# Decoder block with two attention branches, gated merge and convolutional feed-forward

A Trainium2 kernel in Tile, and a series of changes to it. Each change is traced through the code, then its result is given.

The kernel runs one decoder block over 256 tokens, held as two tiles of 128. `load` brings each weight chunk in by DMA and splits it into a rounded part and a remainder, and three matmuls per product accumulate in tiles of tag `bank`, which has eight PSUM slots. For each branch `scores` writes query-by-key products, `softmax` adds `mask3` or `bias` and normalises along the keys, `turn` transposes the result through the PE, and `values` multiplies by `V`. Gates are computed between these steps, two output projections and the convolutional feed-forward follow, and `down` adds the residual and stores each piece. Tile orders the engines by the tile accesses, `after` adds ordering edges, and a tile holds its slot from its first write until its last accessor is done.

## The inputs

The reference program's inputs, by name, type and shape:

~~~text
x: float32 [1, 256, 1024]
attn_norm_g: float32 [1, 1024]
w_in: float32 [1, 1024, 5128]
b_forget: float32 [1, 8]
b_gate: float32 [1, 2, 1024]
moba_q_norm_g: float32 [1, 64]
moba_k_norm_g: float32 [1, 64]
fox_q_norm_g: float32 [1, 64]
fox_k_norm_g: float32 [1, 64]
w_branch_moba: float32 [1, 512, 1024]
w_branch_fox: float32 [1, 512, 1024]
w_out: float32 [1, 1024, 1024]
ffn_norm_g: float32 [1, 1024]
w_ffn_up: float32 [1, 1024, 5632]
ffn_conv_w: float32 [1, 3, 2816]
ffn_conv_b: float32 [1, 2816]
w_ffn_down: float32 [1, 2816, 1024]
~~~

## The kernel

This version passes the check below.

~~~python
from contextlib import ExitStack
import numpy as np
import concourse.bass as bass
import concourse.tile as tile
from concourse import mybir
from concourse._compat import with_exitstack
F32 = mybir.dt.float32
F32R = mybir.dt.float32r
BF16 = mybir.dt.bfloat16
AF = mybir.ActivationFunctionType
ALU = mybir.AluOpType
AX = mybir.AxisListType
PSUM = bass.MemoryType.PSUM
DRAM = bass.MemoryType.DRAM
P = 128
S = 256
NT = 2
D = 1024
KT = D // P
HD = 64
NH = 8
W4 = 512
DFF = 2816
NF = DFF // P
EPS = 1e-6
BIG = 1e30
HALF = 8
RB, HB, AHEAD = 3, 6, 5
NWARM = 9
SOON = 45
GAPS = (160, 96)
HX = S + 8
HEADW = HX + 2 * W4
C_G2, C_BG, C_CW, C_CB, C_QG, C_BF, C_GR = 0, 8, 24, 90, 112, 116, 124
C_END = 156
@with_exitstack
def decoder_block(ctx, tc, a, out):
    nc = tc.nc
    sb = ctx.enter_context(tc.tile_pool(name="sb", bufs=1))
    ps = ctx.enter_context(tc.tile_pool(name="ps", bufs=1, space=PSUM))
    dr = ctx.enter_context(tc.tile_pool(name="dr", bufs=1, space=DRAM))
    ctx.enter_context(tc.manual_schedule(engines={mybir.EngineType.PE}))
    def T(shape, tag, bufs=1, dt=F32):
        return sb.tile(shape, dt, tag=tag, bufs=bufs, name=tag)
    def bank():
        return ps.tile([P, 512], F32, tag="bank", bufs=8, name="bank")
    def gap(tag, n):
        nc.gpsimd.memset(T([P, n // 4], tag), 0.0)
    def T16(n, tag, dt=F32R):
        t = T([P, n * S + 64], tag, 1, dt)
        return t[:, 4:4 + n * S].rearrange("p (k t) -> p k t", k=n)
    gap("gap0", GAPS[0])
    for tag in ("whi", "wlo"):
        T([P, 1088], tag, HB, F32R)
    gap("gap1", GAPS[1])
    for tag in ("xh", "xl", "oh", "ol"):
        T16(KT, tag)
    for tag in ("qT", "kT", "aT"):
        T16(4, tag)
    nc.scalar.preload_act_table_set("natural_log_exp_and_others")
    chunks = [("qkv", m, h) for m in range(4) for h in range(2)]
    chunks += [("wg", c) for c in range(KT)]
    chunks += [("wb", c) for c in range(4)]
    chunks += [("wo", c) for c in range(4)]
    for j in range(NF // 2):
        chunks += [("wu", 2 * j), ("wu", 2 * j + 1)]
        if j > 0:
            chunks.append(("wd", j - 1))
    chunks.append(("wd", NF // 2 - 1))
    units = [(("head", k), 0) for k in range(KT)] + [(c, h) for c in chunks for h in range(2)]
    pos = {u: i for i, u in enumerate(units)}
    split = {}
    loads = {}
    rs_done = []
    state = {"next": 0, "raw": None}
    def after(i, j):
        tc.add_manual_dep(i.ins, j.ins.name, mybir.DependencyInfo(mybir.DependencyClass.NoSync, mybir.DependencyReason.DATA), reason="order")
    def load(upto):
        while state["next"] <= min(upto, len(units) - 1):
            c, h = units[state["next"]]
            if c[0] == "head":
                k = c[1]
                if k < 2:
                    raw = gates[:, 4 * k:4 * k + 4].rearrange("p a b t -> p (a b t)")
                    for s0, s1 in ((0, HX + W4), (HX + W4, HEADW)):
                        loads[c] = nc.sync.dma_start(raw[:, s0:s1], a["head"][k][:, s0:s1])
                    x, g, raw = raw[:, 0:S], raw[:, S:S + 1], raw[:, HX:HEADW]
                    nc.gpsimd.tensor_copy(xT[:, k], x)
                else:
                    if k % 2 == 0:
                        state["raw"] = T([P, 2048], "raw", RB)
                    raw = state["raw"][:, k % 2 * 1024:(k % 2 + 1) * 1024]
                    x, g = xT[:, k], g1[:, k:k + 1]
                    nc.sync.dma_start(x, a["head"][k][:, 0:S])
                    loads[c] = nc.sync.dma_start(raw, a["head"][k][:, HX:HEADW])
                xlo = split_x(k, x, g)
                at, n = 44, 2 if k < 2 else 1
            else:
                at, n = 44 if c[0] == "qkv" else 0, 1
                if h == 0:
                    src = a[c[0]]
                    for j in c[1:]:
                        src = src[j]
                    state["raw"] = T([P, 2048], "raw", RB)
                    loads[c] = nc.sync.dma_start(state["raw"], src)
                raw = state["raw"][:, h * 1024:(h + 1) * 1024]
            hi = T([P, 1088], "whi", HB, F32R)[:, at:at + 1024]
            lo = T([P, 1088], "wlo", HB, F32R)[:, at:at + 1024]
            w = 1024 // n
            for j in range(n):
                s = slice(j * w, (j + 1) * w)
                i = nc.scalar.activation(hi[:, s], raw[:, s], AF.Copy)
                d = nc.vector.tensor_tensor(lo[:, s], raw[:, s], hi[:, s].bitcast(F32), op=ALU.subtract)
                if (c, h) == (("qkv", 0, 1), 0):
                    after(i, rs_done[0])
                    after(d, rs_done[1])
                if c[0] == "head" and j == 0:
                    after(d, xlo)
            if c[0] == "head":
                square_x(k, x, i)
            split[c, h] = (hi, lo)
            state["next"] += 1
    def use(c, h):
        load(min(pos[c, h] + AHEAD, KT + 1) if c[0] == "head" else pos[c, h] + AHEAD)
        return split.pop((c, h))
    gates = T([P, KT, 2, S], "gates")
    sm = T([P, C_END], "sm")
    g1 = T([P, KT], "g1")
    nc.scalar.dma_start(g1, a["g1"])
    def col(c, n=1):
        return sm[:, c:c + n]
    xT = T([P, KT, S], "xT")
    xh = T16(KT, "xh")
    xl = T16(KT, "xl")
    xss = T([P, 2, S], "xss")
    xsq = []
    def split_x(k, x, g):
        if k < 2:
            nc.vector.tensor_scalar_mul(xh[:, k], x, g)
        else:
            nc.scalar.activation(xh[:, k], x, AF.Copy, scale=g)
        return nc.vector.scalar_tensor_tensor(xl[:, k], x, g, xh[:, k].bitcast(F32), op0=ALU.mult, op1=ALU.subtract)
    def square_x(k, x, i):
        sq = T([P, 512], "sq", 2)[:, 0:S]
        after(nc.scalar.activation(sq, x, AF.Square), i)
        if k == 1:
            nc.gpsimd.tensor_tensor(xss[:, 1], xsq[0], sq, op=ALU.add)
        elif k > 1:
            nc.gpsimd.tensor_tensor(xss[:, k % 2], xss[:, (k + 1) % 2], sq, op=ALU.add)
        xsq.append(sq)
    warm = nc.const_aps.tensor(1.0, (P, 512), BF16)
    wp = bank()
    for j in range(NWARM):
        nc.tensor.matmul(wp, warm[:, 0:P], warm, start=True, stop=True)
    load(5)
    ones1 = T([P, 1], "ones1")
    nc.vector.memset(ones1, 1.0)
    cst = T([P, 840], "cst")
    ident = cst[:, 0:128]
    tri = cst[:, 128:256]
    ones = cst[:, 256:384]
    mask3 = cst[:, 384:768]
    cos2 = cst[:, 768:832].rearrange("p (t c) -> p t c", t=NT)
    sel = cst[:, 832:840]
    wfr = T([P, KT, NH], "wfr")
    wfg = T([P, KT, 32], "wfg")
    nc.gpsimd.memset(wfg, 0.0)
    gq = T([P, 2], "gq")
    def tables():
        for t, n in ((sm, "smalls"), (cst, "consts"), (wfr, "wf")):
            after(nc.sync.dma_start(t, a[n]), loads["head", KT - 1])
        nc.vector.tensor_scalar_mul(gq, sm[:, C_QG:C_QG + 4:2], -HD ** -0.5)
        nc.vector.tensor_tensor(wfg[:, :, 0:NH], wfr, g1[:, :, None].to_broadcast([P, KT, NH]), op=ALU.mult)
    def rsqrt_mean(dst, ss, n, shape, tag, bufs=2):
        w = T([P, 3] + shape, tag, bufs)
        v, y, t = w[:, 0], w[:, 1], w[:, 2]
        nc.vector.tensor_scalar(v, ss, 1.0 / n, EPS, op0=ALU.mult, op1=ALU.add)
        i = nc.scalar.activation(t, v, AF.Ln), nc.scalar.activation(y, t, AF.Exp, scale=-0.5)
        nc.vector.scalar_tensor_tensor(t, v, -0.5, y, op0=ALU.mult, op1=ALU.mult)
        nc.vector.tensor_tensor(t, t, y, op=ALU.mult)
        d = nc.vector.scalar_tensor_tensor(dst, t, 1.5, y, op0=ALU.add, op1=ALU.mult)
        return i + (d,)
    rs = T([P, NT], "rs")
    rope = []
    def norm1():
        ssp = bank()
        for t in range(NT):
            nc.tensor.matmul(ssp[:, t:t + 1], xss[:, 1, t * P:(t + 1) * P], ones1, start=True, stop=True)
        rs_done.extend(rsqrt_mean(rs, ssp[:, 0:NT], D, [NT], "rsv")[1:])
        for i in range(2):
            gr = sm[:, C_GR + 16 * i:C_GR + 16 * (i + 1)][:, None, :].to_broadcast([P, NT, 16])
            rc = T([P, NT, 16], f"rc{i}")
            rsn = T([P, NT, 16], f"rsn{i}")
            nc.vector.tensor_tensor(rc, cos2[:, :, 0:16], gr, op=ALU.mult)
            nc.vector.tensor_tensor(rsn, cos2[:, :, 16:32], gr, op=ALU.mult)
            rope.append((rc, rsn))
    V = T([P, NT, 2 * W4], "V")
    def project_qk(k, pts):
        wh, wl = use(("head", k), 0)
        for m, pt in enumerate(pts):
            rh, rl = wh[:, m * W4:(m + 1) * W4], wl[:, m * W4:(m + 1) * W4]
            for i, (lhs, rhs) in enumerate(((xh, rh), (xl, rh), (xh, rl))):
                for t in range(NT):
                    nc.tensor.matmul(pt[t], lhs[:, k, t * P:(t + 1) * P], rhs, start=(k == 0 and i == 0), stop=(k == KT - 1 and i == 2))
    def project(m, pt, h):
        for hh in range(2):
            wh, wl = use(("qkv", m - 2, h), hh)
            for k2 in range(2):
                k = 4 * h + 2 * hh + k2
                rh, rl = wh[:, k2 * 512:(k2 + 1) * 512], wl[:, k2 * 512:(k2 + 1) * 512]
                for i, (lhs, rhs) in enumerate(((xh, rh), (xl, rh), (xh, rl))):
                    for t in range(NT):
                        nc.tensor.matmul(pt[t], lhs[:, k, t * P:(t + 1) * P], rhs, start=(k == 0 and i == 0), stop=(k == KT - 1 and i == 2))
    def finish_v(pt, m):
        for t in range(NT):
            nc.scalar.activation(V[:, t, m * W4:(m + 1) * W4], pt[t], AF.Copy, scale=rs[:, t:t + 1])
    def finish_qk(br, pts):
        n = len(pts)
        ss = T([P, 2, NT, NH], "ss", 2)[:, 0:n]
        for m, (isk, pt) in enumerate(pts):
            for t in range(NT):
                sq = T([P, W4], "sq", 2)
                nc.scalar.activation(sq, pt[t], AF.Square, scale=rs[:, t:t + 1])
                nc.vector.tensor_reduce(ss[:, m, t], sq.rearrange("p (h d) -> p h d", h=NH), axis=AX.X, op=ALU.add)
        f = T([P, 2, NT, NH], "qf", 2)[:, 0:n]
        rsqrt_mean(f.rearrange("p m t h -> p (m t h)"), ss.rearrange("p m t h -> p (m t h)"), HD, [n * NT * NH], "qfv")
        nc.vector.tensor_tensor(f, f, rs[:, None, :, None].to_broadcast([P, n, NT, NH]), op=ALU.mult)
        qns = []
        for m, (isk, pt) in enumerate(pts):
            qn = T([P, NT, NH, HD], "qn", 2)
            qns.append(qn)
            for t in range(NT):
                nc.vector.tensor_tensor(qn[:, t], pt[t].rearrange("p (h d) -> p h d", h=NH),
                                        f[:, m, t, :, None].to_broadcast([P, NH, HD]), op=ALU.mult)
            if br == 0:
                rc, rsn = rope[isk]
                p1 = T([P, NT, NH, 16], "p1", 1)
                p2 = T([P, NT, NH, 16], "p2", 1)
                x16 = qn[:, :, :, 0:16]
                nc.vector.tensor_tensor(p1, x16, rc[:, :, None, :].to_broadcast([P, NT, NH, 16]), op=ALU.mult)
                nc.vector.tensor_tensor(p2, x16, rsn[:, :, None, :].to_broadcast([P, NT, NH, 16]), op=ALU.mult)
                nc.vector.tensor_tensor(qn[:, :, :, 0:8], p1[:, :, :, 0:8], p2[:, :, :, 8:16], op=ALU.add)
                nc.vector.tensor_tensor(qn[:, :, :, 8:16], p1[:, :, :, 8:16], p2[:, :, :, 0:8], op=ALU.add)
        return qns
    qT = T16(4, "qT", F32)
    kT = T16(4, "kT", F32)
    halves = (slice(0, HD), slice(HD, P))
    def turn_qk(qn, br, isk):
        g = col(C_QG + 2 * br + 1) if isk else gq[:, br:br + 1]
        tp = banks()
        for t in range(NT):
            for b in range(4):
                for h, r in enumerate(halves):
                    src = qn[r, t, 2 * b:2 * b + 2].rearrange("p h d -> p (h d)")
                    nc.tensor.transpose(tp[h][:, (4 * t + b) * HD:(4 * t + b + 1) * HD], src, ident[r, r])
        dst = (kT if isk else qT).rearrange("p b (t h c) -> p h t b c", t=NT, h=2)
        for h in range(2):
            src = tp[h].rearrange("p (t b c) -> p t b c", t=NT, b=4)
            nc.scalar.activation(dst[:, h], src, AF.Copy, scale=g)
    rsB = T([P, S], "rsB")
    bias = T([P, NH, 384], "bias")
    cc = T([P, NT, NH], "cc")
    fg = {}
    def forget_a():
        fp = bank()
        for k in range(KT):
            r = slice(32 * (k % 4), 32 * (k % 4 + 1))
            nc.tensor.matmul(fp[r, :S], wfg[:, k], xT[:, k], start=(k < 4), stop=(k >= 4))
        rp = fp[:, S:]
        for t in range(NT):
            nc.tensor.matmul(rp[:, t * P:(t + 1) * P], rs[:, t:t + 1].to_broadcast([P, P]), ident, start=True, stop=True)
        fs = gates[:, 0, 0]
        nc.vector.tensor_copy(fs, fp[:, :S])
        nc.vector.tensor_copy(rsB, rp)
        fg["fs"] = fs
    def row(i):
        return gates[:NH, i // 2, i % 2]
    def forget_b():
        ft = bank()[:NH, 0:S]
        nc.tensor.matmul(ft, sel, fg["fs"], start=True, stop=True)
        nc.vector.tensor_tensor(row(1), ft, rsB[:NH], op=ALU.mult)
    def forget_chain():
        bf = col(C_BF)[:NH]
        z, az, e, u, l, d, r = (row(i) for i in range(1, 8))
        nc.scalar.activation(az, z, AF.Abs, bias=bf)
        nc.scalar.activation(e, az, AF.Exp, scale=-1.0)
        nc.vector.tensor_scalar_add(u, e, 1.0)
        nc.scalar.activation(l, u, AF.Ln)
        nc.scalar.activation(r, l, AF.Exp, scale=-1.0)
        nc.vector.scalar_tensor_tensor(d, u, -1.0, e, op0=ALU.add, op1=ALU.subtract)
        nc.gpsimd.tensor_tensor(d, d, r, op=ALU.mult)
        nc.gpsimd.tensor_tensor(l, l, d, op=ALU.subtract)
        nc.vector.tensor_scalar(z, z, bf, 0.0, op0=ALU.add, op1=ALU.min)
        nc.gpsimd.tensor_tensor(z, z, l, op=ALU.subtract)
        cT = T([NH, S], "cT")
        nc.vector.tensor_tensor_scan(cT, nc.const_aps.tensor(1.0, (NH, S), F32), z, 0.0, ALU.mult, ALU.add)
        cd = dr.tile([NH, S], F32, name="cd")
        nc.gpsimd.dma_start(cd, cT)
        cB = gates[:, 4:].rearrange("p a b t -> p (a b) t")
        nc.gpsimd.dma_start(cB, bass.AP(tensor=cd.tensor, offset=cd.offset, ap=[[0, P], [S, NH], [1, S]]))
        fg.update(cT=cT, cB=cB)
    def forget_c():
        cp = bank()[:, 0:16]
        for t in range(NT):
            nc.tensor.transpose(cp[:, t * NH:(t + 1) * NH], fg["cT"][:, t * P:(t + 1) * P], ident[:NH, :NH])
        nc.vector.tensor_copy(cc, cp.rearrange("p (t h) -> p t h", t=NT))
    def forget_bias():
        for j, (kb, t) in enumerate([(0, 0), (0, 1), (1, 1)]):
            dst = bias[:, :, j * P:(j + 1) * P]
            nc.vector.tensor_tensor(dst, fg["cB"][:, :, kb * P:(kb + 1) * P], cc[:, t, :, None].to_broadcast([P, NH, P]), op=ALU.subtract)
            if j != 1:
                nc.vector.tensor_tensor(dst, dst, mask3[:, None, 0:128].to_broadcast([P, NH, P]), op=ALU.add)
    oh = T16(KT, "oh")
    ol = T16(KT, "ol")
    probs = {}
    last_exp = []
    def scores(br, pairs):
        if len(pairs) == 2:
            sps = [banks() for _ in pairs]
            at = [((0, 0), (0, P)), ((1, 0), (1, P))]
        else:
            sps = [banks() for _ in range(3)]
            at = [((0, 0), (0, P)), ((0, 3 * P), (1, 0)), ((2, 0), (1, S)), ((2, P), (2, S))]
        def piece(n, t, j):
            b, o = at[n][t]
            return sps[b][j][:, o:o + (t + 1) * P]
        for t in range(NT):
            ts, us = slice(t * P, (t + 1) * P), slice(0, (t + 1) * P)
            for n, pair in enumerate(pairs):
                for j, r in enumerate(halves):
                    nc.tensor.matmul(piece(n, t, j), qT[r, pair, ts], kT[r, pair, us], start=True, stop=True)
        for n, pair in enumerate(pairs):
            softmax(br, pair, [[piece(n, t, j) for t in range(NT)] for j in range(2)])
    def softmax(br, pair, sps):
        s = T([P, 2, 384], "s", 4)
        nm = T([P, 2, 2], "nm", 4)
        l = T([P, 2, 2], "l", 4)
        for j in range(2):
            h = 2 * pair + j
            sp = sps[j]
            for i, c in enumerate((slice(0, 128), slice(128, 384))):
                nc.vector.tensor_tensor_reduce(s[:, j, c], sp[i], mask3[:, c] if br == 0 else bias[:, h, c],
                                               scale=1.0, scalar=3e38, op0=ALU.add, op1=ALU.min, accum_out=nm[:, j, i:i + 1])
            for i, c in enumerate((slice(0, 128), slice(128, 384))):
                last_exp[:] = [nc.scalar.activation(s[:, j, c], s[:, j, c], AF.Exp, scale=-1.0, bias=nm[:, j, i:i + 1], accum_out=l[:, j, i:i + 1])]
        r = T([P, 2, 2], "r", 4)
        nc.vector.reciprocal(r, l)
        for j in range(2):
            for i, c in enumerate((slice(0, 128), slice(128, 384))):
                nc.vector.tensor_scalar_mul(s[:, j, c], s[:, j, c], r[:, j, i:i + 1])
        probs[br, pair] = s
    def turn(br):
        pT = T([P, 4, 2, 384], "pT")
        tps = [banks() for _ in range(3)]
        for g in range(24):
            pair, j, b = g // 6, g // 3 % 2, g % 3
            s = probs[br, pair]
            for h, r in enumerate(halves):
                nc.tensor.transpose(tps[g // 8][h][:, g % 8 * HD:(g % 8 + 1) * HD], s[r, j, b * P:(b + 1) * P], ident[r, r])
        dst = pT.rearrange("p q j (b h c) -> p h (q j b) c", b=3, h=2)
        for i in range(3):
            for h in range(2):
                nc.scalar.activation(dst[:, h, 8 * i:8 * i + 8], tps[i][h].rearrange("p (g c) -> p g c", g=8), AF.Copy)
        for pair in range(4):
            probs[br, pair] = pT[:, pair]
    def values(br):
        for pp in range(2):
            op = bank()
            for i, c in enumerate((slice(0, 256), slice(256, 384))):
                for q in range(2):
                    pair = 2 * pp + q
                    for j, r in enumerate(halves):
                        vc = br * W4 + (2 * pair + j) * HD
                        nc.tensor.matmul(op[r, q * S + i * P:(q + 1) * S], V[:, i, vc:vc + HD], probs[br, pair][:, j, c],
                                         start=(i == 0 and q == 0), stop=(i == 1 and q == 1))
            b = slice(4 * br + 2 * pp, 4 * br + 2 * pp + 2)
            o2 = op.rearrange("p (b t) -> p b t", b=2)
            nc.scalar.activation(oh[:, b], o2, AF.Copy)
            nc.vector.tensor_tensor(ol[:, b], o2, oh[:, b].bitcast(F32), op=ALU.subtract)
    def twin(kind, c, dst, mh, ml, late=False, between=None):
        for h in range(2):
            wh, wl = use((kind, c), h)
            turns = [(i, k4) for k4 in range(4) for i in range(2)] if late and h else [(i, k4) for i in range(2) for k4 in range(4)]
            for i, k4 in turns:
                o = dst[:, i * S:(i + 1) * S]
                k = 4 * h + k4
                w = slice(k4 * 256 + i * P, k4 * 256 + (i + 1) * P)
                nc.tensor.matmul(o, wh[:, w], mh[:, k], start=(k == 0 and i == 0), stop=False)
                nc.tensor.matmul(o, wh[:, w], ml[:, k], start=False, stop=False)
                nc.tensor.matmul(o, wl[:, w], mh[:, k], start=False, stop=(k == KT - 1 and i == 1))
            if h == 0 and between:
                between()
    def gate(c):
        gp = bank()
        twin("wg", c, gp, xh, xl)
        nc.vector.tensor_tensor(gates[:, c], gp.rearrange("p (b t) -> p b t", b=2), rsB[:, None, :].to_broadcast([P, 2, S]), op=ALU.mult)
    def gate_sigmoid(c):
        for br in range(2):
            i = nc.scalar.activation(gates[:, c, br], gates[:, c, br], AF.Sigmoid, bias=col(C_BG + br * KT + c))
            after(i, last_exp[0])
        return i
    def soon():
        return tc.high_priority(offset=SOON)
    def banks():
        return [bank() for _ in range(NT)]
    pq, pk, pv = banks(), banks(), banks()
    for k in range(KT):
        project_qk(k, (pq, pk))
        if k == 2:
            tables()
    with soon():
        norm1()
        qn, kn = finish_qk(0, ((0, pq), (1, pk)))
    project(2, pv, 0)
    project(2, pv, 1)
    finish_v(pv, 0)
    pq, pk, pv = banks(), banks(), banks()
    project(3, pq, 0)
    project(3, pq, 1)
    turn_qk(qn, 0, 0)
    with soon():
        forget_a()
    turn_qk(kn, 0, 1)
    with soon():
        qn, = finish_qk(1, ((0, pq),))
    project(4, pk, 0)
    with soon():
        forget_b()
        scores(0, (0, 1))
    forget_chain()
    project(4, pk, 1)
    with soon():
        kn, = finish_qk(1, ((1, pk),))
        scores(0, (2, 3))
    project(5, pv, 0)
    project(5, pv, 1)
    finish_v(pv, 1)
    gate(0)
    with soon():
        forget_c()
        forget_bias()
    turn(0)
    gate(1)
    values(0)
    turn_qk(qn, 1, 0)
    turn_qk(kn, 1, 1)
    gate(2)
    with soon():
        scores(1, (0, 1, 2, 3))
    gate(3)
    gate(4)
    gate(5)
    gate(6)
    turn(1)
    gate(7)
    values(1)
    sig = [gate_sigmoid(c) for c in range(KT)]
    tables = [nc.scalar.preload_act_table_set("natural_log_exp_and_others")]
    for i in sig:
        after(tables[0], i)
    mh = T16(KT, "xh")
    ml = T16(KT, "xl")
    for c in range(4):
        bp = banks()
        for br in range(2):
            wh, wl = use(("wb", c), br)
            for j in range(2):
                o = bp[j][:, br * S:(br + 1) * S]
                for k in range(4):
                    w = slice(k * 256 + j * P, k * 256 + (j + 1) * P)
                    nc.tensor.matmul(o, wh[:, w], oh[:, 4 * br + k], start=(k == 0), stop=False)
                    nc.tensor.matmul(o, wh[:, w], ol[:, 4 * br + k], start=False, stop=False)
                    nc.tensor.matmul(o, wl[:, w], oh[:, 4 * br + k], start=False, stop=(k == 3))
        for j in range(2):
            b = 2 * c + j
            m2 = T([P, 2, S], "sq", 2)
            nc.vector.tensor_tensor(m2, bp[j].rearrange("p (b t) -> p b t", b=2), gates[:, b], op=ALU.mult)
            nc.vector.tensor_tensor(m2[:, 0], m2[:, 0], m2[:, 1], op=ALU.add)
            nc.scalar.activation(mh[:, b], m2[:, 0], AF.Copy)
            nc.vector.tensor_tensor(ml[:, b], m2[:, 0], mh[:, b].bitcast(F32), op=ALU.subtract)
    hh = T16(KT, "oh")
    hl = T16(KT, "ol")
    acc = [bank() for _ in range(4)]
    x1 = xT
    sqs = T([P, S], "sqs")
    for c in range(4):
        for h in range(2):
            wh, wl = use(("wo", c), h)
            j = 2 * (c % 2) + h
            for i in range(2):
                o = acc[j][:, i * S:(i + 1) * S]
                for k4 in range(4):
                    k = 4 * (c // 2) + k4
                    w = slice(k4 * 256 + i * P, k4 * 256 + (i + 1) * P)
                    nc.tensor.matmul(o, wh[:, w], mh[:, k], start=(k == 0 and i == 0), stop=False)
                    nc.tensor.matmul(o, wh[:, w], ml[:, k], start=False, stop=False)
                    nc.tensor.matmul(o, wl[:, w], mh[:, k], start=False, stop=(k == KT - 1 and i == 1))
            if c >= 2:
                xx = x1[:, 2 * j:2 * j + 2]
                nc.vector.tensor_tensor(xx, acc[j].rearrange("p (b t) -> p b t", b=2), xx, op=ALU.add)
                for b in (2 * j, 2 * j + 1):
                    g = col(C_G2 + b)
                    nc.scalar.activation(hh[:, b], x1[:, b], AF.Copy, scale=g)
                    nc.vector.scalar_tensor_tensor(hl[:, b], x1[:, b], g, hh[:, b].bitcast(F32), op0=ALU.mult, op1=ALU.subtract)
                sq = T([P, 2, S], "sq", 2)
                nc.scalar.activation(sq, xx, AF.Square)
                if j == 0:
                    nc.gpsimd.tensor_tensor(sqs, sq[:, 0], sq[:, 1], op=ALU.add)
                else:
                    nc.gpsimd.tensor_tensor(sqs, sqs, sq[:, 0], op=ALU.add)
                    nc.gpsimd.tensor_tensor(sqs, sqs, sq[:, 1], op=ALU.add)
    sp = bank()
    rs2 = T([P, S], "rs2")
    acts = {}
    def up(f):
        up_ = bank()
        twin("wu", f, up_, hh, hl, f == 0, norm2 if f == 1 else None)
        return up_
    def norm2():
        nc.tensor.matmul(sp[:, 0:S], ones, sqs, start=True, stop=True)
        i = rsqrt_mean(rs2, sp[:, 0:S], D, [S], "s", 4)
        after(i[0], tables[0])
        tables.append(nc.scalar.preload_act_table_set("silu_and_others"))
        after(tables[1], i[1])
    def finish_up(f, up_):
        ev = T([P, 2, S], "sq", 2)
        nc.vector.tensor_tensor(ev, up_.rearrange("p (b t) -> p b t", b=2), rs2[:, None, :].to_broadcast([P, 2, S]), op=ALU.mult)
        u, g = ev[:, 0], ev[:, 1]
        w = T([P, 3, S], "s", 4)
        cv, sl, av = w[:, 0], w[:, 1], w[:, 2]
        nc.scalar.activation(cv, g, AF.Identity, scale=col(C_CW + 2 * NF + f), bias=col(C_CB + f))
        nc.vector.scalar_tensor_tensor(cv[:, 1:], g[:, 0:S - 1], col(C_CW + NF + f), cv[:, 1:], op0=ALU.mult, op1=ALU.add)
        nc.vector.scalar_tensor_tensor(cv[:, 2:], g[:, 0:S - 2], col(C_CW + f), cv[:, 2:], op0=ALU.mult, op1=ALU.add)
        i = nc.scalar.activation(sl, cv, AF.Silu)
        if f < 2:
            after(i, tables[1])
        nc.vector.tensor_tensor(av, u, sl, op=ALU.mult)
        if f % 2 == 0:
            acts[f // 2] = T16(4, ("qT", "kT", "aT")[f // 2 % 3])
        ah, al = acts[f // 2][:, f % 2], acts[f // 2][:, 2 + f % 2]
        nc.scalar.activation(ah, av, AF.Copy)
        nc.vector.tensor_tensor(al, av, ah.bitcast(F32), op=ALU.subtract)
    acc = [bank() for _ in range(5)]
    yy = T([P, KT, S], "gates")
    def down(p):
        ac = acts.pop(p)
        last = p == NF // 2 - 1
        w2 = [use(("wd", p), h) for h in range(2)]
        order = [(h, d) for d in ((0, 1), (2, 3), (4, 5), (6,), (7,)) for h in range(2)] if last else [(h, (d,)) for h in range(2) for d in range(KT)]
        for h, ds in order:
            wh, wl = w2[h]
            ah, al = ac[:, h], ac[:, 2 + h]
            for d in ds:
                b = 4 if d == 7 else d // 2
                c = d % 2 if d < 6 else 0
                o = acc[b][:, c * S:(c + 1) * S]
                w = slice(d * P, (d + 1) * P)
                nc.tensor.matmul(o, wh[:, w], ah, start=(p == 0 and h == 0 and c == 0), stop=False)
                nc.tensor.matmul(o, wh[:, w], al, start=False, stop=False)
                nc.tensor.matmul(o, wl[:, w], ah, start=False, stop=(last and h == 1 and d == ds[-1]))
            if last and h == 1:
                n = len(ds)
                y = yy[:, ds[0]:ds[0] + n]
                nc.vector.tensor_tensor(y, acc[b][:, 0:n * S].rearrange("p (b t) -> p b t", b=n), x1[:, ds[0]:ds[0] + n], op=ALU.add)
                nc.sync.dma_start(out[:, ds[0]:ds[0] + n], y)
    for j in range(NF // 2):
        u = up(2 * j)
        if j > 0:
            finish_up(2 * j, u)
        v = up(2 * j + 1)
        if j == 0:
            finish_up(0, u)
        finish_up(2 * j + 1, v)
        if j > 0:
            down(j - 1)
    down(NF // 2 - 1)
def _layout(i):
    f = np.float32
    x = i["x"][0]
    w = i["w_in"][0]
    k128 = lambda m: m.reshape(-1, P, m.shape[1]).transpose(1, 0, 2)
    c = np.ascontiguousarray
    a = {}
    qkv = w[:, :6 * W4].reshape(2, 4, P, 6, W4)
    a["qkv"] = c(qkv[:, :, :, 2:].transpose(3, 0, 2, 1, 4).reshape(4, 2, P, 2048))
    a["head"] = c(np.concatenate([x.T.reshape(KT, P, S), np.tile(i["attn_norm_g"][0].reshape(KT, P, 1), (1, 1, 8)), qkv[:, :, :, 0:2].reshape(KT, P, 2 * W4)], 2))
    a["wf"] = c(k128(w[:, 6 * W4:6 * W4 + NH]))
    wg = w[:, 6 * W4 + NH:].reshape(KT, P, 2, KT, P)
    a["wg"] = c(wg.transpose(3, 1, 0, 2, 4).reshape(KT, P, 2048))
    wb = np.concatenate([i["w_branch_moba"][0], i["w_branch_fox"][0]]).reshape(KT, P, 4, 256)
    a["wb"] = c(wb.transpose(2, 1, 0, 3).reshape(4, P, 2048))
    wo = i["w_out"][0].reshape(2, 4, P, 2, 2, 256)
    a["wo"] = c(wo.transpose(0, 3, 2, 4, 1, 5).reshape(4, P, 2048))
    wu = i["w_ffn_up"][0].reshape(KT, P, 2, NF, P)
    a["wu"] = c(wu.transpose(3, 1, 0, 2, 4).reshape(NF, P, 2048))
    a["wd"] = c(i["w_ffn_down"][0].reshape(NF // 2, 2, P, D).transpose(0, 2, 1, 3).reshape(NF // 2, P, 2048))
    sm = np.empty((P, C_END), f)
    a["g1"] = c(i["attn_norm_g"][0].reshape(KT, P).T)
    sm[:, C_G2:C_G2 + 8] = i["ffn_norm_g"][0].reshape(KT, P).T
    sm[:, C_BG:C_BG + 16] = i["b_gate"][0].reshape(2 * KT, P).T
    sm[:, C_CW:C_CW + 66] = i["ffn_conv_w"][0].reshape(3 * NF, P).T
    sm[:, C_CB:C_CB + 22] = i["ffn_conv_b"][0].reshape(NF, P).T
    gm = ["moba_q_norm_g", "moba_k_norm_g", "fox_q_norm_g", "fox_k_norm_g"]
    for j, n in enumerate(gm):
        sm[0:64, C_QG + j] = sm[64:128, C_QG + j] = i[n][0]
        if j < 2:
            sm[0:16, C_QG + j] = sm[64:80, C_QG + j] = 1.0
            sm[:, C_GR + 16 * j:C_GR + 16 * (j + 1)] = i[n][0][None, 0:16]
    sm[:, C_BF:C_BF + 8] = 0.0
    sm[0:8, C_BF] = i["b_forget"][0]
    a["smalls"] = sm
    cs = np.zeros((P, 840), f)
    cs[:, 0:128] = np.eye(P)
    tri = np.tril(np.ones((P, P), f))
    cs[:, 128:256] = tri.T
    cs[:, 256:384] = 1.0
    mask = np.where(tri > 0, f(0), f(BIG))
    cs[:, 384:512] = mask
    cs[:, 640:768] = mask
    inv = np.power(f(500000.0), -np.arange(HALF, dtype=f) * f(2.0) / f(16)).astype(f)
    ang = np.arange(S, dtype=f)[:, None] * inv[None]
    co, si = np.cos(ang), np.sin(ang)
    tab = np.concatenate([co, co, si, -si], 1).reshape(NT, P, 32).transpose(1, 0, 2)
    cs[:, 768:832] = tab.reshape(P, 64)
    cs[np.arange(P) % 32 < NH, 832 + np.arange(P)[np.arange(P) % 32 < NH] % 32] = 1.0
    a["consts"] = cs
    return a
def kernel(**inputs):
    import concourse.bacc as bacc
    from concourse.bass_utils import run_bass_kernel_spmd
    inputs = {k: np.asarray(v) for k, v in inputs.items()}
    arrays = _layout(inputs)
    nc = bacc.Bacc("TRN2", target_bir_lowering=False, num_devices=1, dynamic_dma_scratch_size=4096)
    args = {n: nc.dram_tensor("in_" + n, v.shape, mybir.dt.from_np(v.dtype), kind="ExternalInput").ap() for n, v in arrays.items()}
    out = nc.dram_tensor("out_0", (P, KT, S), F32, kind="ExternalOutput").ap()
    with tile.TileContext(nc) as tc:
        decoder_block(tc, args, out)
    r = run_bass_kernel_spmd(nc, [{"in_" + n: v for n, v in arrays.items()}], core_ids=[0])
    return np.ascontiguousarray(r.results[0]["out_0"].transpose(2, 1, 0)).reshape(1, S, D)
~~~

## The check

Each version is built for the chip and then run in the instruction-level simulator with its race detector on. The run must end, and the outputs must be finite and agree with the reference within bounds. A version can fail by a data race (a PSUM bank conflict among them), a semaphore race, a deadlock, NaN or inf, wrong values, a read of memory that it has not written, or a refusal by the build. The simulator fills memory that was never written with NaN and refuses most reads of bytes that still belong to an earlier tile. Tile gives a tile its slot at its first write; tiles of one tag take their slots in the order in which the code first writes them, while other ready work may be reordered; a deadlock over slots is found when the kernel is built.

## Change 1, to the kernel above

~~~diff
--- before.py
+++ after.py
@@ -149,9 +149,9 @@
             nc.gpsimd.tensor_tensor(xss[:, k % 2], xss[:, (k + 1) % 2], sq, op=ALU.add)
         xsq.append(sq)
     warm = nc.const_aps.tensor(1.0, (P, 512), BF16)
-    wp = bank()
+    wp = [bank() for _ in range(8)]
     for j in range(NWARM):
-        nc.tensor.matmul(wp, warm[:, 0:P], warm, start=True, stop=True)
+        nc.tensor.matmul(wp[j % 8], warm[:, 0:P], warm, start=True, stop=True)
     load(5)
     ones1 = T([P, 1], "ones1")
     nc.vector.memset(ones1, 1.0)
~~~

The change replaces the single warm-up PSUM tile by a list of eight `bank` tiles and lets the `NWARM` matmuls write them in rotation. Two things are to be checked: whether the ninth matmul's return to `wp[0]` writes a bank that this tile still owns, and whether all eight slots of tag `bank` come free for `pq`, `pk`, `pv` and the tiles after them.

`NWARM = 9`, so `wp[j % 8]` takes the indices 0 to 7 and then 0 again. Each `wp` tile is `[P, 512]` in F32, one whole bank, and tag `bank` has `bufs=8`, so the first eight matmuls can take eight distinct slots. A tile is released only after all its accessors, and the ninth matmul is an accessor of `wp[0]`. That bank still belongs to `wp[0]` when the ninth matmul writes it. Nothing reads any `wp` tile, so the second write loses nothing.

The nine matmuls read only the constant `warm`, so no release of a `wp` tile waits on later work, and all eight slots come free. The next tiles written are `pq` and `pk`, four of them, then `ssp` and `pv`. The TensorE page of the Trainium skill states that matmuls complete in program order, so the warm-up results land first. The first matmul into each `pq` and `pk` tile has `k == 0 and i == 0`, hence `start`, and covers 128 partitions and 512 columns. Every warm-up sum there is overwritten.

Verdict: it passes the check.

Result: the version passed the check.

## Change 2, to the kernel above

~~~diff
--- before.py
+++ after.py
@@ -29,6 +29,7 @@
 NWARM = 9
 SOON = 45
 GAPS = (160, 96)
+QUARTERS = ((0, 1), (3, 2))
 HX = S + 8
 HEADW = HX + 2 * W4
 C_G2, C_BG, C_CW, C_CB, C_QG, C_BF, C_GR = 0, 8, 24, 90, 112, 116, 124
@@ -294,22 +295,25 @@
         nc.gpsimd.tensor_tensor(z, z, l, op=ALU.subtract)
         cT = T([NH, S], "cT")
         nc.vector.tensor_tensor_scan(cT, nc.const_aps.tensor(1.0, (NH, S), F32), z, 0.0, ALU.mult, ALU.add)
+        swapped = T([NH, P], "cS")
+        for c in range(2):
+            nc.gpsimd.tensor_copy(swapped[:, c * HD:(c + 1) * HD], cT[:, S - (c + 1) * HD:S - c * HD])
         cd = dr.tile([NH, S], F32, name="cd")
         nc.gpsimd.dma_start(cd, cT)
         cB = gates[:, 4:].rearrange("p a b t -> p (a b) t")
         nc.gpsimd.dma_start(cB, bass.AP(tensor=cd.tensor, offset=cd.offset, ap=[[0, P], [S, NH], [1, S]]))
-        fg.update(cT=cT, cB=cB)
+        fg.update(cS=(cT[:, 0:P], swapped), cB=cB)
     def forget_c():
         cp = bank()[:, 0:16]
         for t in range(NT):
-            nc.tensor.transpose(cp[:, t * NH:(t + 1) * NH], fg["cT"][:, t * P:(t + 1) * P], ident[:NH, :NH])
+            nc.tensor.transpose(cp[:, t * NH:(t + 1) * NH], fg["cS"][t], ident[:NH, :NH])
         nc.vector.tensor_copy(cc, cp.rearrange("p (t h) -> p t h", t=NT))
     def forget_bias():
         for j, (kb, t) in enumerate([(0, 0), (0, 1), (1, 1)]):
             dst = bias[:, :, j * P:(j + 1) * P]
             nc.vector.tensor_tensor(dst, fg["cB"][:, :, kb * P:(kb + 1) * P], cc[:, t, :, None].to_broadcast([P, NH, P]), op=ALU.subtract)
             if j != 1:
-                nc.vector.tensor_tensor(dst, dst, mask3[:, None, 0:128].to_broadcast([P, NH, P]), op=ALU.add)
+                nc.vector.tensor_tensor(dst, dst, mask3[:, None, j * P:(j + 1) * P].to_broadcast([P, NH, P]), op=ALU.add)
     oh = T16(KT, "oh")
     ol = T16(KT, "ol")
     probs = {}
@@ -366,13 +370,16 @@
     def values(br):
         for pp in range(2):
             op = bank()
-            for i, c in enumerate((slice(0, 256), slice(256, 384))):
+            for b, (i, t) in enumerate(((0, 0), (0, 1), (1, 1))):
                 for q in range(2):
                     pair = 2 * pp + q
                     for j, r in enumerate(halves):
                         vc = br * W4 + (2 * pair + j) * HD
-                        nc.tensor.matmul(op[r, q * S + i * P:(q + 1) * S], V[:, i, vc:vc + HD], probs[br, pair][:, j, c],
-                                         start=(i == 0 and q == 0), stop=(i == 1 and q == 1))
+                        p = probs[br, pair][:, j, b * P:(b + 1) * P]
+                        if t:
+                            p = p.rearrange("p (h c) -> p h c", h=2)[:, ::-1]
+                        nc.tensor.matmul(op[r, q * S + t * P:q * S + (t + 1) * P], V[:, i, vc:vc + HD], p,
+                                         start=(b == 0 and q == 0), stop=(b == 2 and q == 1))
             b = slice(4 * br + 2 * pp, 4 * br + 2 * pp + 2)
             o2 = op.rearrange("p (b t) -> p b t", b=2)
             nc.scalar.activation(oh[:, b], o2, AF.Copy)
@@ -616,7 +623,7 @@
     cs[:, 256:384] = 1.0
     mask = np.where(tri > 0, f(0), f(BIG))
     cs[:, 384:512] = mask
-    cs[:, 640:768] = mask
+    cs[:, 640:768] = np.concatenate([mask[64:], mask[:64]])
     inv = np.power(f(500000.0), -np.arange(HALF, dtype=f) * f(2.0) / f(16)).astype(f)
     ang = np.arange(S, dtype=f)[:, None] * inv[None]
     co, si = np.cos(ang), np.sin(ang)
~~~

The change swaps the 64-row halves of the second query tile in the last mask block and in the columns `forget_c` transposes, and reverses those halves of `probs` in `values`. Two things are to be checked: whether the second-tile rows that `scores` writes have the order that `mask3`, `cc` and `values` assume, and whether the three-block accumulation into `op` starts each column exactly once.

`scores` still uses `ts = slice(t * P, (t + 1) * P)`, so partition p of the second tile holds query 128+p, and `turn` keeps that order as columns. The new constant `np.concatenate([mask[64:], mask[:64]])` gives row 0 the row `mask[64]` and row 64 the row `mask[0]`. Query 128 may therefore see keys up to 192, while query 192 sees only key 128 of its tile. Branch 0 reads this block through `mask3`, branch 1 through `forget_bias`. The swapped `cc` is constant along a row and cancels in the softmax.

`values` then applies `[:, ::-1]`, so columns 128..191 of `op` take partitions 64..127, which are queries 192..255. Token 128 receives the attention of query 192.

In `op`, `start` holds for `b == 0 and q == 0`, once per half `r`. By the Trainium skill's PSUM page this clears the whole bank's written bits on those quadrants, so later columns overwrite once and block 2 adds to block 1. The accumulation is right, but tokens 128 to 255 carry the wrong queries.

Verdict: it gives wrong values.

Result: the version gave wrong values.

~~~text
output 0 (1, 256, 1024): relative error 9.842e-01 (under 2e-2 is asked for); farthest at (0, 149, 617): 30.898292541503906 for -53.39474105834961
~~~

## Change 3, to the kernel above

~~~diff
--- before.py
+++ after.py
@@ -29,6 +29,7 @@
 NWARM = 9
 SOON = 45
 GAPS = (160, 96)
+QUARTERS = ((0, 1), (3, 2))
 HX = S + 8
 HEADW = HX + 2 * W4
 C_G2, C_BG, C_CW, C_CB, C_QG, C_BF, C_GR = 0, 8, 24, 90, 112, 116, 124
@@ -294,22 +295,25 @@
         nc.gpsimd.tensor_tensor(z, z, l, op=ALU.subtract)
         cT = T([NH, S], "cT")
         nc.vector.tensor_tensor_scan(cT, nc.const_aps.tensor(1.0, (NH, S), F32), z, 0.0, ALU.mult, ALU.add)
+        swapped = T([NH, P], "cS")
+        for c in range(2):
+            nc.gpsimd.tensor_copy(swapped[:, c * HD:(c + 1) * HD], cT[:, S - (c + 1) * HD:S - c * HD])
         cd = dr.tile([NH, S], F32, name="cd")
         nc.gpsimd.dma_start(cd, cT)
         cB = gates[:, 4:].rearrange("p a b t -> p (a b) t")
         nc.gpsimd.dma_start(cB, bass.AP(tensor=cd.tensor, offset=cd.offset, ap=[[0, P], [S, NH], [1, S]]))
-        fg.update(cT=cT, cB=cB)
+        fg.update(cS=(cT[:, 0:P], swapped), cB=cB)
     def forget_c():
         cp = bank()[:, 0:16]
         for t in range(NT):
-            nc.tensor.transpose(cp[:, t * NH:(t + 1) * NH], fg["cT"][:, t * P:(t + 1) * P], ident[:NH, :NH])
+            nc.tensor.transpose(cp[:, t * NH:(t + 1) * NH], fg["cS"][t], ident[:NH, :NH])
         nc.vector.tensor_copy(cc, cp.rearrange("p (t h) -> p t h", t=NT))
     def forget_bias():
         for j, (kb, t) in enumerate([(0, 0), (0, 1), (1, 1)]):
             dst = bias[:, :, j * P:(j + 1) * P]
             nc.vector.tensor_tensor(dst, fg["cB"][:, :, kb * P:(kb + 1) * P], cc[:, t, :, None].to_broadcast([P, NH, P]), op=ALU.subtract)
             if j != 1:
-                nc.vector.tensor_tensor(dst, dst, mask3[:, None, 0:128].to_broadcast([P, NH, P]), op=ALU.add)
+                nc.vector.tensor_tensor(dst, dst, mask3[:, None, j * P:(j + 1) * P].to_broadcast([P, NH, P]), op=ALU.add)
     oh = T16(KT, "oh")
     ol = T16(KT, "ol")
     probs = {}
@@ -325,10 +329,13 @@
             b, o = at[n][t]
             return sps[b][j][:, o:o + (t + 1) * P]
         for t in range(NT):
-            ts, us = slice(t * P, (t + 1) * P), slice(0, (t + 1) * P)
             for n, pair in enumerate(pairs):
-                for j, r in enumerate(halves):
-                    nc.tensor.matmul(piece(n, t, j), qT[r, pair, ts], kT[r, pair, us], start=True, stop=True)
+                for c, q in enumerate(QUARTERS[t]):
+                    for j, r in enumerate(halves):
+                        nc.tensor.matmul(piece(n, t, j)[halves[c], 0:(q + 1) * HD], qT[r, pair, q * HD:(q + 1) * HD], kT[r, pair, 0:(q + 1) * HD], start=True, stop=True)
+                    if q % 2 == 0:
+                        for j, r in enumerate(halves):
+                            nc.tensor.matmul(piece(n, t, j)[halves[c], (q + 1) * HD:(q + 2) * HD], warm[r, 0:HD], warm[r, 0:HD], start=True, stop=True)
         for n, pair in enumerate(pairs):
             softmax(br, pair, [[piece(n, t, j) for t in range(NT)] for j in range(2)])
     def softmax(br, pair, sps):
@@ -366,13 +373,16 @@
     def values(br):
         for pp in range(2):
             op = bank()
-            for i, c in enumerate((slice(0, 256), slice(256, 384))):
+            for b, (i, t) in enumerate(((0, 0), (0, 1), (1, 1))):
                 for q in range(2):
                     pair = 2 * pp + q
                     for j, r in enumerate(halves):
                         vc = br * W4 + (2 * pair + j) * HD
-                        nc.tensor.matmul(op[r, q * S + i * P:(q + 1) * S], V[:, i, vc:vc + HD], probs[br, pair][:, j, c],
-                                         start=(i == 0 and q == 0), stop=(i == 1 and q == 1))
+                        p = probs[br, pair][:, j, b * P:(b + 1) * P]
+                        if t:
+                            p = p.rearrange("p (h c) -> p h c", h=2)[:, ::-1]
+                        nc.tensor.matmul(op[r, q * S + t * P:q * S + (t + 1) * P], V[:, i, vc:vc + HD], p,
+                                         start=(b == 0 and q == 0), stop=(b == 2 and q == 1))
             b = slice(4 * br + 2 * pp, 4 * br + 2 * pp + 2)
             o2 = op.rearrange("p (b t) -> p b t", b=2)
             nc.scalar.activation(oh[:, b], o2, AF.Copy)
@@ -616,7 +626,7 @@
     cs[:, 256:384] = 1.0
     mask = np.where(tri > 0, f(0), f(BIG))
     cs[:, 384:512] = mask
-    cs[:, 640:768] = mask
+    cs[:, 640:768] = np.concatenate([mask[64:], mask[:64]])
     inv = np.power(f(500000.0), -np.arange(HALF, dtype=f) * f(2.0) / f(16)).astype(f)
     ang = np.arange(S, dtype=f)[:, None] * inv[None]
     co, si = np.cos(ang), np.sin(ang)
~~~

The change computes scores by 64-query quarters in the order of `QUARTERS`, fills unseen key columns from `warm`, and reorders mask, forget columns and `values` to match. Two things are to be checked: whether every column of `piece` that `softmax` reads has been written on both partition halves, and whether `scores`, `mask3`, `cc` and `values` agree on the second tile's query order.

`softmax` reads 128 columns of `piece` for t=0 and 256 for t=1, on all 128 partitions. For t=0, quarter 0 writes columns 0:64 on partitions 0..63, `warm` writes 64:128 there, and quarter 1 writes 0:128 on partitions 64..127. For t=1, quarter 3 writes 0:256 on partitions 0..63; quarter 2 writes 0:192 on partitions 64..127 and `warm` writes 192:256. Nothing is left unwritten. Each region has a single matmul with `start=True`, which clears written bits but not neighbouring data. A filled entry is a sum of 64 ones, finite, and its mask entry is `BIG`, so its exponential is zero.

`QUARTERS[1] = (3, 2)` puts queries 192..255 on partitions 0..63 and 128..191 on 64..127. The last mask block has rows `mask[64:]` then `mask[:64]`, and `forget_bias` adds that block for j=2. `swapped` takes `cT` columns 192:256 and then 128:192, so `cc[:, 1]` matches. `turn` keeps partition order as columns, and `[:, ::-1]` in `values` restores 128..191 before 192..255.

Verdict: it passes the check.

Result: the version passed the check.

## Change 4, on top of change 3

~~~diff
--- before.py
+++ after.py
@@ -150,9 +150,9 @@
             nc.gpsimd.tensor_tensor(xss[:, k % 2], xss[:, (k + 1) % 2], sq, op=ALU.add)
         xsq.append(sq)
     warm = nc.const_aps.tensor(1.0, (P, 512), BF16)
-    wp = bank()
+    wp = [bank() for _ in range(8)]
     for j in range(NWARM):
-        nc.tensor.matmul(wp, warm[:, 0:P], warm, start=True, stop=True)
+        nc.tensor.matmul(wp[j % 8], warm[:, 0:P], warm, start=True, stop=True)
     load(5)
     ones1 = T([P, 1], "ones1")
     nc.vector.memset(ones1, 1.0)
~~~

The change spreads the warm-up matmuls over eight `bank` tiles in rotation, in a kernel whose `scores` also uses `warm` as an operand. Two things are to be checked: whether the eight `wp` tiles give back their slots of tag `bank` before later tiles need them, and whether `softmax` reads only `piece` columns that matmuls in `scores` have written.

Nine matmuls write `wp[j % 8]`: tiles 1 to 7 once, `wp[0]` at j=0 and j=8. Eight full-bank tiles fit the `bufs=8` slots of tag `bank`, and `wp[0]` keeps its slot until its second matmul. The operands are only the constant `warm`, and no instruction reads a `wp` tile, so every release waits on warm-up matmuls alone. All eight slots come free for `pq` and `pk`, whose first matmuls start with `k == 0 and i == 0` over the whole bank.

A later `sps` bank reuses such a slot, so `softmax` must read only what `scores` has written. For t=0 the matmuls write 64×64 by quarter 0, 64×64 from `warm` and 64×128 by quarter 1, which is 128×128. For t=1 they write 64×256 by quarter 3, 64×192 by quarter 2 and 64×64 from `warm`, which is 128×256. Those are the full widths of `sp[0]` and `sp[1]`. `warm` is the constant from `nc.const_aps.tensor`, not a `wp` tile, so the filler stays 64, and `BIG` masks it.

Verdict: it passes the check.

Result: the version passed the check.

## Change 5, on top of change 3

~~~diff
--- before.py
+++ after.py
@@ -313,7 +313,7 @@
             dst = bias[:, :, j * P:(j + 1) * P]
             nc.vector.tensor_tensor(dst, fg["cB"][:, :, kb * P:(kb + 1) * P], cc[:, t, :, None].to_broadcast([P, NH, P]), op=ALU.subtract)
             if j != 1:
-                nc.vector.tensor_tensor(dst, dst, mask3[:, None, j * P:(j + 1) * P].to_broadcast([P, NH, P]), op=ALU.add)
+                nc.vector.tensor_tensor(dst, dst, mask3[:, None, 0:128].to_broadcast([P, NH, P]), op=ALU.add)
     oh = T16(KT, "oh")
     ol = T16(KT, "ol")
     probs = {}
@@ -329,13 +329,10 @@
             b, o = at[n][t]
             return sps[b][j][:, o:o + (t + 1) * P]
         for t in range(NT):
+            ts, us = slice(t * P, (t + 1) * P), slice(0, (t + 1) * P)
             for n, pair in enumerate(pairs):
-                for c, q in enumerate(QUARTERS[t]):
-                    for j, r in enumerate(halves):
-                        nc.tensor.matmul(piece(n, t, j)[halves[c], 0:(q + 1) * HD], qT[r, pair, q * HD:(q + 1) * HD], kT[r, pair, 0:(q + 1) * HD], start=True, stop=True)
-                    if q % 2 == 0:
-                        for j, r in enumerate(halves):
-                            nc.tensor.matmul(piece(n, t, j)[halves[c], (q + 1) * HD:(q + 2) * HD], warm[r, 0:HD], warm[r, 0:HD], start=True, stop=True)
+                for j, r in enumerate(halves):
+                    nc.tensor.matmul(piece(n, t, j), qT[r, pair, ts], kT[r, pair, us], start=True, stop=True)
         for n, pair in enumerate(pairs):
             softmax(br, pair, [[piece(n, t, j) for t in range(NT)] for j in range(2)])
     def softmax(br, pair, sps):
~~~

The change returns `scores` to one matmul per query tile and half, and makes `forget_bias` add the first 128 columns of `mask3` to both diagonal blocks. Two things are to be checked: whether the mask block `forget_bias` adds has the row order of `cc`, and whether the second-tile rows from `scores` have the order that `mask3`, `cS` and `values` use.

`mask3[:, None, 0:128]` has row p for local query p. `swapped` still puts `cT` columns 192:256 first, so row 0 of `cc[:, 1]` belongs to token 192. The two orders differ, yet `cc` is subtracted from a whole row and cancels in the softmax. For branch 1 the mask therefore suits the rows that `scores` writes.

`scores` now uses `ts = slice(t * P, (t + 1) * P)`, so partition p of the second tile is query 128+p. Branch 0 adds `mask3` directly, and its last block still begins with `mask[64]`: query 128 sees keys up to 192, and query 192 sees only key 128 of its tile.

`turn` turns partition order into column order, and `values` still applies `[:, ::-1]` to both second-tile blocks, in both branches. Columns 128..191 of `op` therefore take partitions 64..127, now queries 192..255. In branch 1 token 128 receives the attention of query 192, later keys included. The halves of tokens 128 to 255 are exchanged in `oh` and `ol`, and the output is wrong there.

Verdict: it gives wrong values.

Result: the version gave wrong values.

~~~text
output 0 (1, 256, 1024): relative error 9.928e-01 (under 2e-2 is asked for); farthest at (0, 231, 484): -42.28962326049805 for 35.330223083496094
~~~

## Change 6, on top of change 3

~~~diff
--- before.py
+++ after.py
@@ -43,6 +43,8 @@
     ctx.enter_context(tc.manual_schedule(engines={mybir.EngineType.PE}))
     def T(shape, tag, bufs=1, dt=F32):
         return sb.tile(shape, dt, tag=tag, bufs=bufs, name=tag)
+    def flip(a):
+        return a.rearrange("p (h c) -> p h c", h=2)[:, ::-1]
     def bank():
         return ps.tile([P, 512], F32, tag="bank", bufs=8, name="bank")
     def gap(tag, n):
@@ -254,10 +256,11 @@
                 for h, r in enumerate(halves):
                     src = qn[r, t, 2 * b:2 * b + 2].rearrange("p h d -> p (h d)")
                     nc.tensor.transpose(tp[h][:, (4 * t + b) * HD:(4 * t + b + 1) * HD], src, ident[r, r])
-        dst = (kT if isk else qT).rearrange("p b (t h c) -> p h t b c", t=NT, h=2)
+        dst = (kT if isk else qT).rearrange("p b (m c) -> p m b c", m=4)
+        places = (slice(2, 0, -1), slice(3, None, -3)) if isk else (slice(0, 4, 2), slice(1, 4, 2))
         for h in range(2):
             src = tp[h].rearrange("p (t b c) -> p t b c", t=NT, b=4)
-            nc.scalar.activation(dst[:, h], src, AF.Copy, scale=g)
+            nc.scalar.activation(dst[:, places[h]], src, AF.Copy, scale=g)
     rsB = T([P, S], "rsB")
     bias = T([P, NH, 384], "bias")
     cc = T([P, NT, NH], "cc")
@@ -309,10 +312,15 @@
             nc.tensor.transpose(cp[:, t * NH:(t + 1) * NH], fg["cS"][t], ident[:NH, :NH])
         nc.vector.tensor_copy(cc, cp.rearrange("p (t h) -> p t h", t=NT))
     def forget_bias():
-        for j, (kb, t) in enumerate([(0, 0), (0, 1), (1, 1)]):
+        for j, (kb, t) in enumerate([(0, 0), (1, 1), (0, 1)]):
             dst = bias[:, :, j * P:(j + 1) * P]
-            nc.vector.tensor_tensor(dst, fg["cB"][:, :, kb * P:(kb + 1) * P], cc[:, t, :, None].to_broadcast([P, NH, P]), op=ALU.subtract)
-            if j != 1:
+            src = fg["cB"][:, :, kb * P:(kb + 1) * P]
+            if kb:
+                d4, src = (v.rearrange("p n (h c) -> p n h c", h=2) for v in (dst, src))
+                nc.vector.tensor_tensor(d4, src[:, :, ::-1], cc[:, t, :, None, None].to_broadcast([P, NH, 2, HD]), op=ALU.subtract)
+            else:
+                nc.vector.tensor_tensor(dst, src, cc[:, t, :, None].to_broadcast([P, NH, P]), op=ALU.subtract)
+            if j != 2:
                 nc.vector.tensor_tensor(dst, dst, mask3[:, None, j * P:(j + 1) * P].to_broadcast([P, NH, P]), op=ALU.add)
     oh = T16(KT, "oh")
     ol = T16(KT, "ol")
@@ -331,11 +339,13 @@
         for t in range(NT):
             for n, pair in enumerate(pairs):
                 for c, q in enumerate(QUARTERS[t]):
+                    seen, unseen = (slice(0, (q + 1) * HD), slice((q + 1) * HD, P)) if t == 0 else (slice((3 - q) * HD, S), slice(0, (3 - q) * HD))
+                    keys = slice(seen.start + (1 - t) * P, seen.stop + (1 - t) * P)
                     for j, r in enumerate(halves):
-                        nc.tensor.matmul(piece(n, t, j)[halves[c], 0:(q + 1) * HD], qT[r, pair, q * HD:(q + 1) * HD], kT[r, pair, 0:(q + 1) * HD], start=True, stop=True)
+                        nc.tensor.matmul(piece(n, t, j)[halves[c], seen], qT[r, pair, q * HD:(q + 1) * HD], kT[r, pair, keys], start=True, stop=True)
                     if q % 2 == 0:
                         for j, r in enumerate(halves):
-                            nc.tensor.matmul(piece(n, t, j)[halves[c], (q + 1) * HD:(q + 2) * HD], warm[r, 0:HD], warm[r, 0:HD], start=True, stop=True)
+                            nc.tensor.matmul(piece(n, t, j)[halves[c], unseen], warm[r, 0:HD], warm[r, 0:HD], start=True, stop=True)
         for n, pair in enumerate(pairs):
             softmax(br, pair, [[piece(n, t, j) for t in range(NT)] for j in range(2)])
     def softmax(br, pair, sps):
@@ -371,22 +381,28 @@
         for pair in range(4):
             probs[br, pair] = pT[:, pair]
     def values(br):
-        for pp in range(2):
-            op = bank()
-            for b, (i, t) in enumerate(((0, 0), (0, 1), (1, 1))):
-                for q in range(2):
-                    pair = 2 * pp + q
-                    for j, r in enumerate(halves):
-                        vc = br * W4 + (2 * pair + j) * HD
-                        p = probs[br, pair][:, j, b * P:(b + 1) * P]
-                        if t:
-                            p = p.rearrange("p (h c) -> p h c", h=2)[:, ::-1]
-                        nc.tensor.matmul(op[r, q * S + t * P:q * S + (t + 1) * P], V[:, i, vc:vc + HD], p,
-                                         start=(b == 0 and q == 0), stop=(b == 2 and q == 1))
-            b = slice(4 * br + 2 * pp, 4 * br + 2 * pp + 2)
-            o2 = op.rearrange("p (b t) -> p b t", b=2)
-            nc.scalar.activation(oh[:, b], o2, AF.Copy)
-            nc.vector.tensor_tensor(ol[:, b], o2, oh[:, b].bitcast(F32), op=ALU.subtract)
+        ops, first = banks(), bank()
+        firsts = first.rearrange("p (b t) -> p b t", b=8)
+        def product(o, r, k, b, c, pair, j, start, stop):
+            vc = br * W4 + (2 * pair + j) * HD
+            p = probs[br, pair][:, j, b * P:(b + 1) * P]
+            p = flip(p) if b else p.rearrange("p (h c) -> p h c", h=2)
+            nc.tensor.matmul(o, V[r, k, vc:vc + HD], p[r, c], start=start, stop=stop)
+        one, both = slice(0, 1), slice(0, 2)
+        for k, b, c, t in ((0, 0, slice(1, 2), slice(HD, P)), (0, 2, both, slice(P, S)), (1, 1, slice(1, 2), slice(P + HD, S))):
+            for pair in range(4):
+                for j, m in enumerate(halves):
+                    o = ops[pair // 2][m, pair % 2 * S + t.start:pair % 2 * S + t.stop]
+                    product(o, slice(0, P), k, b, c, pair, j, b == 0 and pair % 2 == 0, False)
+        for pair in range(4):
+            for j, m in enumerate(halves):
+                o = ops[pair // 2][m, pair % 2 * S + P:pair % 2 * S + P + HD]
+                product(firsts[m, pair], halves[0], 0, 0, one, pair, j, pair == 0, pair == 3)
+                product(o, halves[1], 1, 1, one, pair, j, False, pair % 2 == 1)
+        for o, b, t in ((firsts[:, 0:4], 0, slice(0, HD)),) + tuple((ops[i].rearrange("p (b t) -> p b t", b=2)[:, :, HD:], 2 * i, slice(HD, S)) for i in range(2)):
+            b = slice(4 * br + b, 4 * br + b + o.shape[1])
+            nc.scalar.activation(oh[:, b, t], o, AF.Copy)
+            nc.vector.tensor_tensor(ol[:, b, t], o, oh[:, b, t].bitcast(F32), op=ALU.subtract)
     def twin(kind, c, dst, mh, ml, late=False, between=None):
         for h in range(2):
             wh, wl = use((kind, c), h)
@@ -626,7 +642,7 @@
     cs[:, 256:384] = 1.0
     mask = np.where(tri > 0, f(0), f(BIG))
     cs[:, 384:512] = mask
-    cs[:, 640:768] = np.concatenate([mask[64:], mask[:64]])
+    cs[:, 512:640] = np.roll(mask, (64, 64), (0, 1))
     inv = np.power(f(500000.0), -np.arange(HALF, dtype=f) * f(2.0) / f(16)).astype(f)
     ang = np.arange(S, dtype=f)[:, None] * inv[None]
     co, si = np.cos(ang), np.sin(ang)
~~~

The change stores the key quarters of `kT` in a new order, rearranges scores, bias and mask to suit, and splits `values` into narrower products with a separate `first` bank. Two things are to be checked: whether the accumulations in `ops` and `first` start once per bank and partition half, and whether each product pairs `V` and `probs` partitions that hold the same keys.

In the first loop of `values`, `start` holds for `b == 0 and pair % 2 == 0`, once per `ops` bank and half `m`; `first` is started at `pair == 0`, once per half. By the PSUM page of the Trainium skill, each start clears the written bits of the whole bank on its quadrants. Columns 128..255 of each pair are then overwritten by block 2, and block 1 adds to them. Columns 0..63 of a pair in `ops` stay unwritten, but the copies read from `HD:` on. The accumulations hold.

For keys, `places` is `(slice(2, 0, -1), slice(3, None, -3))`, so `kT` holds quarters 3, 2, 0, 1. Columns 0:128 of the second-tile `piece` are keys 192..255 and then 128..191. After `turn`, block 1 of `probs` has key 192+p on partition p below 64 and key 64+p above.

`finish_v` scales the rows of `pt[1]` but keeps their order, so `V[p, 1]` is token 128+p. `product` with `k=1` and `b=1` pairs the weight of key 192 with the value of token 128. Queries 128..191 use `V[64:128, 1]`, tokens 192..255, under weights for keys 128..191. Tokens 128 to 255 come out wrong.

Verdict: it gives wrong values.

Result: the version gave wrong values.

~~~text
output 0 (1, 256, 1024): relative error 8.636e-01 (under 2e-2 is asked for); farthest at (0, 243, 105): 34.984840393066406 for -43.80323791503906
~~~
